# A change to a kernel

A Trainium2 kernel in raw Bass. Each change is traced through the code before it is run; then its result is given, and at the end why.

## The inputs

From the reference program:

~~~python
D_MODEL = 1024
BATCH = 1
SEQ = 512
DEPTH = 2
DEC_BATCH = 1
DEC_SEQ = 64
PAST_LEN = 1024
CHUNK = 64
HEAD_DIM = 64
A_HEADS = 4
A_WIDTH = A_HEADS * HEAD_DIM
A_BAND_CHUNKS = 8
A_WINDOW = A_BAND_CHUNKS * CHUNK
REL_MAX = 128
REL_SIZE = REL_MAX + CHUNK
B_HEADS = 8
B_WIDTH = B_HEADS * HEAD_DIM
Q_BLOCK = 128
C_GROUPS = 4
C_GROUP_W = 64
C_WIDTH = C_GROUPS * C_GROUP_W
C_CHUNK = 128
N_BRANCH = 3
P_TOTAL = 3 * A_WIDTH + 3 * B_WIDTH + B_HEADS + 2 * C_WIDTH + N_BRANCH * D_MODEL
D_FF = 2752
FFN_RES = 0.5
N_MOD = 9
RMS_EPS = 1e-6
NEG_INF = -1e30
FORGET_BIAS_INIT = 3.0
kernel_name = "hybrid_streaming_encoder_step"
_drawn_inputs = setup_inputs
def setup_inputs(seed: int = 0) -> dict:
    key = jax.random.key(seed)
    ks = jax.random.split(key, 26)
    def nrm(k, shape, s=1.0):
        return jax.random.normal(k, shape, jnp.float32) * s
    a_rows = min(A_WINDOW, PAST_LEN)
    return {
        "x_prompt": nrm(ks[0], (BATCH, SEQ, D_MODEL)),
        "x_sample": nrm(ks[1], (DEC_BATCH, DEC_SEQ, D_MODEL)),
        "c_prompt": nrm(ks[2], (BATCH, D_MODEL)),
        "c_sample": nrm(ks[3], (DEC_BATCH, D_MODEL)),
        "cache_a_k": nrm(ks[4], (DEPTH, DEC_BATCH, a_rows, A_HEADS, HEAD_DIM)),
        "cache_a_v": nrm(ks[5], (DEPTH, DEC_BATCH, a_rows, A_HEADS, HEAD_DIM)),
        "cache_b_k": nrm(ks[6], (DEPTH, DEC_BATCH, PAST_LEN, B_HEADS, HEAD_DIM)),
        "cache_b_v": nrm(ks[7], (DEPTH, DEC_BATCH, PAST_LEN, B_HEADS, HEAD_DIM)),
        "cache_b_logf": jax.nn.log_sigmoid(FORGET_BIAS_INIT + nrm(ks[8], (DEPTH, DEC_BATCH, PAST_LEN, B_HEADS))),
        "w_ada": nrm(ks[9], (DEPTH, D_MODEL, N_MOD * D_MODEL), 0.5 * D_MODEL ** -0.5),
        "b_ada": nrm(ks[10], (DEPTH, N_MOD * D_MODEL), 0.02),
        "norm_g": 1.0 + nrm(ks[11], (DEPTH, 6, D_MODEL), 0.01),
        "ffn_w1": nrm(ks[12], (DEPTH, 2, D_MODEL, 2 * D_FF), D_MODEL ** -0.5),
        "ffn_w2": nrm(ks[13], (DEPTH, 2, D_FF, D_MODEL), D_FF ** -0.5),
        "w_in": nrm(ks[14], (DEPTH, D_MODEL, P_TOTAL), D_MODEL ** -0.5),
        "b_forget": FORGET_BIAS_INIT + nrm(ks[15], (DEPTH, B_HEADS), 0.1),
        "b_gate": nrm(ks[16], (DEPTH, N_BRANCH * D_MODEL), 0.02),
        "a_rel_bias": nrm(ks[17], (DEPTH, A_HEADS, REL_SIZE), 0.5),
        "c_vnorm_g": 1.0 + nrm(ks[18], (DEPTH, C_WIDTH), 0.01),
        "c_spatial_w": nrm(ks[19], (DEPTH, C_GROUPS, C_CHUNK, C_CHUNK), C_CHUNK ** -0.5),
        "c_spatial_b": 1.0 + nrm(ks[20], (DEPTH, C_GROUPS, C_CHUNK), 0.1),
        "w_br_a": nrm(ks[21], (DEPTH, A_WIDTH, D_MODEL), A_WIDTH ** -0.5),
        "w_br_b": nrm(ks[22], (DEPTH, B_WIDTH, D_MODEL), B_WIDTH ** -0.5),
        "w_br_c": nrm(ks[23], (DEPTH, C_WIDTH, D_MODEL), C_WIDTH ** -0.5),
        "w_out": nrm(ks[24], (DEPTH, D_MODEL, D_MODEL), D_MODEL ** -0.5),
    }
def setup_inputs(seed=0):
    import zlib
    import numpy as np
    out = dict(_drawn_inputs(seed))
    spreads = {}
    factors = {'cache_b_logf': 46.388,
     'norm_g': 5.156,
     'b_gate': 8.0,
     'a_rel_bias': 3.011,
     'c_vnorm_g': 22.884,
     'cache_b_v': 3.444,
     'b_forget': 4.128}
    for name, (base, spread) in spreads.items():
        noise = np.random.default_rng([zlib.crc32(name.encode()), seed]).standard_normal(out[name].shape)
        drawn = base * np.exp(spread * noise) if base else spread * noise
        out[name] = jnp.asarray(drawn.astype(out[name].dtype))
    for name, factor in factors.items():
        out[name] = (out[name] * factor).astype(out[name].dtype)
    return out
~~~

## The kernel

This version passes the check below. Parts that the changes do not touch are left out, as marked.

~~~python
import numpy as np
import concourse.bass as bass
from concourse import mybir
F32 = mybir.dt.float32
F32R = mybir.dt.float32r
ACT = mybir.ActivationFunctionType
ALU = mybir.AluOpType
AXX = mybir.AxisListType.X
P = 128
D_MODEL = 1024
SEQ = 512
DEC = 64
TOK = SEQ + DEC
HALF = TOK // 2
DEPTH = 2
# ... lines 16 to 23 left out
KD = D_MODEL // P
# ... lines 25 to 41 left out
NCONST, NMASK = 2, 3
IDENT, ONES = range(NCONST)
# ... lines 44 to 56 left out
          ("f1b", F1_CHUNKS), ("f2b", KF)]
GROUPS = [("f1a", KF - 1, KF - 1), ("f2a", KD // 2, KD // 2), ("tri", 2 * NP + 1, NP + 1), ("uc", 1, 1),
          ("gate", 3 * KD, 3 * KD), ("out", 4, 3), ("f1b", KF - 1, KF - 1), ("f2b", KD // 2, KD // 2)]
N_MODS = DEPTH * N_MOD
FIRST_MODS = (1, 0)
RING_FROM = 2 * KD
ADA_PART = {(0, "a"): (16, 64), (0, "b"): (64, 96), (1, "a"): (96, 144), (1, "b"): (144, 144)}
ADA_COLS = 256
def running(counts):
    at, base = [0] * (len(counts[0]) - 1), {}
    for name, *n in counts:
        base[name] = tuple(at)
        at = [x + y for x, y in zip(at, n)]
    return base, tuple(at)
CHUNK_AT, (CHUNK_N,) = running(CHUNKS)
GROUP_AT, GROUP_N = running(GROUPS)
TOTAL = DEPTH * CHUNK_N
def chunk(l, ph, i):
    return l * CHUNK_N + CHUNK_AT[ph][0] + i
F1_SLOTS = KF - 2
def ada_slot(l, ab, s):
    a, b = ADA_PART[l, ab]
    return range(min(b, a + 2 * s), min(b, a + 2 * s + 2))
def f2_tiles(o):
    return range(o * KF, (o + 1) * KF)
def f2_count(l, ab, o):
    inside = [u for u in range(KD) if f2_tiles(u)[-1] % CHUNK_TILES != CHUNK_TILES - 1]
    return (2 * l + (ab == "b")) * len(inside) + sum(u <= o for u in inside)
BOTH = (0, 1)
# ... lines 86 to 92 stand in the diff
OUT_HALVED = (KD - 3, KD - 2, KD - 1)
OUT_PIECES = [(o, BOTH) for o in range(KD - 3)] + [(o, (b,)) for b in BOTH for o in OUT_HALVED]
PIECES = (F2_PIECES, OUT_PIECES, F2_PIECES)
PIECE_AT = (0, len(F2_PIECES), len(F2_PIECES) + len(OUT_PIECES))
N_PIECES = sum(len(x) for x in PIECES)
HALVES_AT = (0, 1, 1 + len(OUT_HALVED))
N_HALVES = 2 + len(OUT_HALVED)
MIX_AT = SLOTS - 1
TAIL_AT = SLOTS - 2
H_GROUPS = ((0, 1), (1, 2), (2, 4), (4, 6), (6, 8))
OUT_H = ((0, 4), (4, 6), (6, 8))
def pieces(j, b=None):
    want = BOTH if b is None else (b,)
    return [p for p, (_, halves) in enumerate(PIECES[j]) if halves == want]
def y_pair(j, o):
    if j == 1 and o == KD - 3:
        return 2, 0
    return o % 2, o // 2 - (j == 1 and o == KD - 1)
def last_piece(j, b):
    return PIECE_AT[j] + pieces(j, b)[-1]
def columns(b):
    return slice(b * HALF, (b + 1) * HALF)
def moving(b):
    return columns(0) if b == 0 else slice(HALF, TOK + SH)
def spans(halves):
    all_spans = [(0, 0, slice(0, HALF)), (1, 0, slice(HALF, SEQ)), (1, 1, slice(SEQ, TOK))]
    return [s for s in all_spans if s[0] in halves]
def is_last(l, j):
    return l == DEPTH - 1 and j == 2
# ... lines 122 to 125 left out
        self.sem = nc.alloc_semaphore(name)
        self.per_layer, self.slots, self.step = per_layer, slots, step
    def done(self, l, n):
        return (l * self.per_layer + n + 1) * self.step + self.slots
# ... lines 130 to 149 left out
    done, end = STAGE_ENDS[st - 1] if st else LEAD, st * TRI + (part + 1) * KD
# ... lines 151 to 180 left out
def build_program(nc, ins, outs):
# ... lines 182 to 212 left out
    const = sb("const", [P, NCONST, P])
# ... lines 214 to 229 left out
    sq_h = sb("sq_h", [P, KD, TOK], at=big + 5 * TOK * 4)
# ... lines 231 to 279 left out
    ps = nc.alloc_psum_tensor("ps", [P, 8, 512], F32)
    pair = [ps[:, 2 * p:2 * p + 2, 0:HALF] for p in range(4)]
# ... lines 282 to 295 left out
    def two(ap):
        return ap.rearrange("p (b n) -> p b n", b=2)
    S = lambda *a, **k: Signal(nc, *a, **k)
# ... lines 299 to 303 left out
    first_full = [S(f"first_full{s}", 0, step=16) for s in range(4)]
    first_used = S("first_used", 0)
    ada_full = [S(f"ada_full{s}", 0, step=16) for s in (0, 1)]
    ada_used = S("ada_used", 0)
    ada_copied = S("ada_copied", 0)
    ada_turned = S("ada_turned", 0)
    ada_added = S("ada_added", 0)
    f2_done = S("f2_done", 0)
    alt_taken = S("alt_taken", 2)
    prod_hi = S("prod_hi", 2 * KF + KD)
    prod_lo = S("prod_lo", 2 * KF + KD)
    hid_ready = S("hid_ready", 2 * KF)
    merged = S("merged", KD)
    start_sq = S("start_sq", 0)
    start_summed = S("start_summed", 0)
    start_taken = S("start_taken", 0)
    start_stat = S("start_stat", 0)
    start_est = S("start_est", 0)
    start_folded = S("start_folded", 0)
    start_shift = S("start_shift", 0)
    post_ready = S("post_ready", 3)
    shift_high = S("shift_high", 3, 1)
    y_half = S("y_half", N_HALVES)
    sq_ready = S("sq_ready", N_PIECES)
    z_half = S("z_half", 3)
    y_added = S("y_added", N_PIECES, 2)
    sum_y_ready = S("sum_y_ready", 6)
    est_ready = S("est_ready", 6)
    h_ready = S("h_ready", 6 * len(H_GROUPS))
# ... lines 333 to 340 stand in the diff
    raw_taken = S("raw_taken", 1)
    sil_ready = S("sil_ready", 2 * KF)
    g_scaled = S("g_scaled", 4)
    tail_made = S("tail_made", 2)
    tail_in = S("tail_in", 2, step=32)
    q_scaled = S("q_scaled", NP)
    v_scaled = S("v_scaled", NP)
    sig_ready = S("sig_ready", 3 * KD)
    cond_in = S("cond_in", 0, step=16)
    h_in = S("h_in", 0, step=16)
    start_in = S("start_in", 0, step=16)
    small_in = S("small_in", 0, step=16)
    roll_out = S("roll_out", 2, step=16)
    mix_in = S("mix_in", 7, step=16)
    cond_ready = S("cond_ready", 1)
    eps_ready = S("eps_ready", 1)
    nxt_full = S("nxt_full", 3)
    logits_turned = S("logits_turned", 1)
    f_neg = S("f_neg", 1)
    f_exp = S("f_exp", 1)
    f_sums_in = S("f_sums_in", 1)
    f_sums = S("f_sums", 1)
    f_rows_ready = S("f_rows_ready", 1)
    vc_turned = S("vc_turned", 1)
    vc_copied = S("vc_copied", 1)
    vc_ready = S("vc_ready", 1)
    mixed = S("mixed", 1)
    mix_ready = S("mix_ready", 1)
    strip_in = S("strip_in", A_PAIRS, step=16)
# ... lines 370 to 396 left out
    def x_index(n, b, k):
        return (n * 2 + b) * KD + k
    def h_index(j, b, k):
        return (j * 2 + b) * len(H_GROUPS) + next(i for i, (k0, k1) in enumerate(H_GROUPS) if k0 <= k < k1)
# ... lines 401 to 411 left out
    def _(sp):
        sp.dma_start(cond[:, :, :], ins["cond"]).then_inc(cond_in.sem, 16)
        sp.dma_start(h[:, :, :], ins["x"]).then_inc(h_in.sem, 16)
        for name, dst in (("const", const[:, :, :]), ("b_ada", ada_all[:, :, :])):
# ... lines 416 to 474 left out
        for b in BOTH:
            for k0, k1 in OUT_H:
                sp.wait_ge(h_ready.sem, h_ready.done(DEPTH - 1, h_index(2, b, k1 - 1)))
                sp.dma_start(outs["h"][:, k0:k1, columns(b)], h[:, k0:k1, columns(b)]).then_inc(out_h.sem, 16)
    @block.tensor
    def _(pe):
        credits(pe, [prob_turned, o_summed])
        mm, turn_in = nc.tensor.matmul, nc.tensor.transpose
        def split_tile(out, c, t, hi, lo, cols, first, last, halves=BOTH):
            s = c % SLOTS
            wh, wl = w_hi[:, s, t * P:(t + 1) * P], w_lo[:, s, t * P:(t + 1) * P]
            for n, (w, xx) in enumerate(((wh, hi), (wh, lo), (wl, hi))):
                for b in halves[::-1] if cols is columns and n == 1 else halves:
                    width = cols(b).stop - cols(b).start
                    r = mm(ps[:, 2 * out + b, 0:width], w, xx[:, cols(b)],
                           start=first and n == 0, stop=last and n == 2)
            return r
        def tail_tile(out, c, t, halves):
            s, k = c % SLOTS, KF - 1
            for w in (w_hi, w_lo):
                for b in halves:
                    r = mm(ps[:, 2 * out + b, 0:HALF], w[:, s, t * P:(t + 1) * P], hid_hi[:, k, columns(b)],
                           start=False, stop=w is w_lo)
            return r
        def chunk_ready(c):
            pe.wait_ge(lo_ready.sem, lo_ready.done(0, c))
        def pair_free(l, ph, p, i):
            pe.wait_ge(acc_free[p].sem, acc_free[p].free(l, GROUP_AT[ph][p] + i))
        def whole_chunk(l, ph, i, p, group, hi, lo, cols, gate=None):
            c = chunk(l, ph, i)
            chunk_ready(c)
            pair_free(l, ph, p, group)
            for t in range(KD):
                if gate is not None:
                    gate(t)
                r = split_tile(p, c, t, hi[:, t, :], lo[:, t, :], cols, t == 0, t == KD - 1)
            r.then_inc(chunk_done.sem, 1)
        def x_half(l, ph, s, k, b):
            return split_tile(s, chunk(l, ph, s), k, x_hi[:, k, :], x_lo[:, k, :], moving, k == 0, k == KD - 1, (b,))
# ... lines 514 to 528 stand in the diff
        def first_group(l, ph, n):
            j = (l, n - 1) if n else (l - 1, 2)
            first = (l, n) == (0, 0)
            def some(b, group, ks):
                for k in ks:
                    pe.wait_ge(x_ready.sem, x_ready.done(l, x_index(n, b, k)))
                    for s in group:
                        r = x_half(l, ph, s, k, b)
                        if b and k == KD - 1:
                            r.then_inc(chunk_done.sem, 1)
            for s in (0, 1):
                chunk_ready(chunk(l, ph, s))
            some(0, (0, 1), (0, 1))
            chunk_ready(chunk(l, ph, 2))
            some(0, (2,), (0, 1))
# ... lines 544 to 553 stand in the diff
            for s in (0, 1):
# ... lines 555 to 562 stand in the diff
                for b in BOTH:
                    for n in range(BANDS):
                        r = mm(start_ps[n * BAND:(n + 1) * BAND, b, :], const[:, ONES, 0:BAND],
                               sq_in[:, k0 + n, columns(b)], start=k0 == 0, stop=k0 > 0)
            r.then_inc(start_summed.sem, 1)
        def start_sum():
            pe.wait_ge(start_taken.sem, start_taken.done(0, 0))
            for b in BOTH:
                r = mm(start_ps[:, b, :], const[:, ONES, :], start_bands[:, columns(b)], start=True, stop=True)
            r.then_inc(start_stat.sem, 1)
        def ada_slice(n, w, out):
            k = n % KD
            for j in range(4):
                r = mm(out[32 * j:32 * j + 32, :], cond_s[:, 2 * k:2 * k + 32], w[:, j * ADA_COLS:(j + 1) * ADA_COLS],
                       start=k == 0, stop=k == KD - 1)
            return r
        def first_ada(m):
            for n in range(m * KD, m * KD + KD):
                if n == FIRST_MODS[0] * KD + KD // 2:
                    start_sum()
                if n % (KD // 2) == 0:
                    half = first_full[n // (KD // 2)]
                    pe.wait_ge(half.sem, half.done(0, 0))
                r = ada_slice(n, ada_first[:, n, :], first_ps)
            r.then_inc(first_used.sem, 1)
            ada_turn_in(FIRST_MODS.index(m), first_turn[m])
        def ada_piece(n):
            m, k = divmod(n, KD)
            pe.wait_ge(ada_full[n % 2].sem, ada_full[n % 2].done(0, (n - RING_FROM) // 2))
            if k == 0:
                pe.wait_ge(ada_copied.sem, ada_copied.done(0, m - 1))
            ada_slice(n, ada_w[:, n % 2, :], ada_ps).then_inc(ada_used.sem, 1)
        def ada_turn_in(n, out):
            pe.wait_ge(ada_copied.sem, ada_copied.done(0, n))
            for q in (0, 1):
                r = turn_in(out[:, q * P:(q + 1) * P], ada_sum[:, q * P:(q + 1) * P], const[:, IDENT, :])
# ... lines 599 to 604 left out
        def ffn(l, ab, n):
# ... lines 606 to 619 left out
            for o in range(KD - 1):
                pair_free(l, ph, o % 2, o // 2)
                for t in f2_tiles(o):
# ... lines 623 to 627 left out
                    if k < KF - 1:
                        r = split_tile(o % 2, c, t % CHUNK_TILES, hid_hi[:, k, :], hid_lo[:, k, :], columns,
                                       k == 0, False)
                    else:
                        r = tail_tile(o % 2, c, t % CHUNK_TILES, BOTH)
# ... lines 633 to 639 left out
            for b in BOTH:
                for t in f2_tiles(o):
# ... lines 642 to 646 left out
                    if k < KF - 1:
                        r = split_tile(o % 2, c, t % CHUNK_TILES, hid_hi[:, k, :], hid_lo[:, k, :], columns,
# ... lines 649 to 657 left out
        def out_products(l):
            for i in range(KD - 3):
                whole_chunk(l, "out", i, *y_pair(1, i), m_hi, m_lo, columns,
                            gate=(lambda t: pe.wait_ge(prod_lo.sem, prod_lo.done(l, KF + t))) if i == 0 else None)
            for b in BOTH:
                for i in OUT_HALVED:
# ... lines 664 to 668 left out
                    for k in range(KD):
                        if b and i == KD - 3 and k == 5:
                            sum_of_y(l, 1, 0)
                        r = split_tile(p, c, k, m_hi[:, k, :], m_lo[:, k, :], columns, k == 0, k == KD - 1, (b,))
# ... lines 673 to 708 left out
        def before_pairs(l):
# ... lines 710 to 714 left out
            for t in range(NT):
                m = P if t < 4 else DEC
                r = turn_in(ps[0:m, 4, t * 8:t * 8 + 8], nxt[0:8, 2, t * P:t * P + m], const[0:8, IDENT, 0:8])
# ... lines 718 to 720 left out
            for t in range(NT):
                m = P if t < 4 else DEC
                for c in (0, 1):
                    at = (t % 2) * 256 + c * P
                    r = turn_in(ps[0:m, 5 + t // 2, at:at + P], nxt[:, c, t * P:t * P + m], const[:, IDENT, :])
# ... lines 726 to 728 left out
            mm(ps[0:B_HEADS, 4, 128:128 + DEC], logf[0:DEC, 4, :], mask[0:DEC, TRI_LE, 0:DEC],
               start=True, stop=True)
            pe.wait_ge(vc_copied.sem, vc_copied.done(l, 0))
            for t in range(4):
                o = ps[0:B_HEADS, 7, t * P:(t + 1) * P]
                mm(o, logf[:, t, :], mask[:, TRI_LE, :], start=True, stop=t == 0)
                if t:
                    mm(o, earlier_f[:, t, :], const[:, ONES, :], start=False, stop=True)
            for t in range(8):
                o = ps[0:B_HEADS, 5 + t // 4, (t % 4) * P:(t % 4 + 1) * P]
                r = mm(o, cache_f[:, t, :], mask[:, TRI_GT, :], start=True, stop=t == 7)
                if t < 7:
                    r = mm(o, later_f[:, t, :], const[:, ONES, :], start=False, stop=True)
# ... lines 742 to 745 left out
            for T in (0, 1):
                for hh in (0, 1):
                    g, rows = 2 * T + hh, slice(HD * hh, HD * hh + HD)
                    for n in range(4):
                        mm(ps[rows, 5 + T, n * P:(n + 1) * P], v_tok_c[:, n, g * HD:(g + 1) * HD],
                           w_mix[:, g, :], start=True, stop=True)
                    r = mm(ps[rows, 7, T * DEC:(T + 1) * DEC], v_tok_c[0:DEC, 4, g * HD:(g + 1) * HD],
# ... lines 753 to 755 left out
        def stage(l, st, cached, seg0, work):
            base = st * UNITS
            def scores(pair_no, e=0):
# ... lines 759 to 765 left out
                for hh in (0, 1):
# ... lines 767 to 772 left out
                    r = mm(out, q_st[rows, i * P:i * P + m], k, start=True, stop=True)
                    if i < 4 or hh:
                        r.then_inc(scores_ready.sem, 1)
            def turn(u):
# ... lines 777 to 780 left out
                if u // 2 == SAMPLE:
# ... lines 782 to 784 left out
                    for b, w in blocks:
                        at = b % S_PART * P
                        out = turned[0:w, at:at + P] if b < 2 * S_PART else turned_more
                        r = turn_in(out, prob[:, place(SU), b * P:b * P + w], const[:, IDENT, :])
                    r.then_inc(prob_turned.sem, 1)
                    return
                for b in range(nb):
                    w = min(P, nk - b * P)
                    out = turned[0:w, b * m:(b + 1) * m]
                    r = turn_in(out, prob[0:m, place(u), b * P:b * P + w], const[0:m, IDENT, 0:m])
                r.then_inc(prob_turned.sem, 1)
            def weigh(pair_no):
# ... lines 797 to 803 left out
                for b in range(nb):
                    w = min(P, nk - b * P)
                    for hh in (0, 1):
# ... lines 807 to 815 left out
                        r = mm(att_out[cols, 0:m], v, pt, start=b == 0, stop=b == nb - 1)
# ... lines 817 to 820 left out
            for t in range(NT):
                m = P if t < 4 else DEC
                out = turned[:, t * P:(t + 1) * P] if t < 4 else v_more
                r = turn_in(out, v_st[:, t * P:t * P + m], const[:, IDENT, :])
# ... lines 825 to 860 left out
        def merge(l):
            for m in range(KD):
# ... lines 863 to 873 left out
                for t0, t1, p, group in ((0, 2, 1, 1), (2, 6, 0, 2), (6, 8, 1, 2)):
                    pair_free(l, "gate", p, 3 * m + group)
                    for t in range(t0, t1):
                        r = split_tile(p, c, t, o_hi[:, t, :], o_lo[:, t, :], columns, t == t0, t == t1 - 1)
# ... lines 878 to 894 left out
    def _(act):
        credits(act, [prob_t_ready, acc_free[0]])
        A, copy = nc.scalar.activation, nc.scalar.copy
# ... lines 898 to 907 left out
        def ffn_up(l, ab):
# ... lines 909 to 915 left out
            else:
                act.preload_act_table(ACT.Silu)
                first_raw(l, ab)
                split_hi()
            for i in range(KF - 1):
                if i == 1:
                    split_hi()
                if i < 2:
                    act.wait_ge(g_scaled.sem, g_scaled.done(l, (ab == "b") * 2 + i))
                else:
                    split_hi()
                    act.wait_ge(acc_free[0].sem, acc_free[0].done(l, GROUP_AT[ph][0] + i - 1))
                for g, part in ((0, slice(0, SEQ)), (1, slice(SEQ, TOK))):
                    r = A(sil[:, i, part], sil[:, i, part], ACT.Silu, bias=c_col[:, 2 * (i % 2), g:g + 1])
                r.then_inc(sil_ready.sem, 1)
                act.wait_ge(hid_ready.sem, hid_ready.done(l, mine + i))
                copy(hid_hi[:, i, :], hid[:, i, :]).then_inc(prod_hi.sem, 1)
                if i > 1:
                    split_hi()
            split_hi()
            act.wait_ge(tail_in.sem, tail_in.done(l, ab == "b"))
            A(tail_gu[0:TAIL, :], tail_gu[0:TAIL, :], ACT.Silu)
            A(tail_ug[TAIL:P, :], tail_ug[TAIL:P, :], ACT.Silu).then_inc(sil_ready.sem, 1)
            act.wait_ge(hid_ready.sem, hid_ready.done(l, mine + KF - 1))
            copy(hid_hi[:, KF - 1, :], tail_hid[:, :]).then_inc(prod_hi.sem, 1)
        def first_raw(l, ab):
            ph = "f1" + ab
            for s, dst in ((1, hid[:, 0, :]), (0, sil[:, 0, :]), (2, sil[:, 1, :])):
                chunk_over(l, ph, s)
# ... lines 945 to 955 stand in the diff
            act.drain()
            A(rms[:, EST, :], rms[:, EST, :], ACT.Exp, scale=-0.5).then_inc(est_h_ready.sem, 1)
        def evict(l, j, p):
            o, halves = PIECES[j][p]
            n, out = PIECE_AT[j] + p, y_pair(j, o)[0]
            act.wait_ge(y_added.sem, y_added.free(l, n))
            if halves == BOTH:
                A(two(sq[:, n % 2, 0:TOK]), pair[out], ACT.Square).then_inc(sq_ready.sem, 1)
            else:
                A(sq[:, n % 2, columns(halves[0])], pair[out][:, halves[0], :], ACT.Square).then_inc(sq_ready.sem, 1)
            for b, g, part in spans(halves):
                r = A(z[:, o, part], pair[out][:, b, part.start - b * HALF:part.stop - b * HALF],
                      ACT.Identity, scale=post_gate[:, j, o, g:g + 1])
            if 1 in halves:
                if out < 2:
                    r.then_inc(acc_free[out].sem, 1)
            elif o == KD - 1:
                r.then_inc(z_half.sem, 1)
        def estimate(l, j, b):
            act.wait_ge(sum_y_ready.sem, sum_y_ready.done(l, 2 * j + b))
            A(rms[:, EST, columns(b)], sum_y[b], ACT.Ln, scale=1.0 / D_MODEL, bias=eps_t[:, 0:1])
            act.drain()
            A(rms[:, EST, columns(b)], rms[:, EST, columns(b)], ACT.Exp, scale=-0.5).then_inc(est_ready.sem, 1)
        def make_x(l, n, b, k):
            for _, g, part in spans((b,)):
                r = A(x_hi[:, k, part], h[:, k, part], ACT.Copy, scale=pre_scale[:, n, k, g:g + 1])
            r.then_inc(x_high.sem, 1)
        def square_h(l, j, b, k):
            A(sq_h[:, k, columns(b)], h[:, k, columns(b)], ACT.Square).then_inc(sq_h_ready.sem, 1)
# ... lines 985 to 994 left out
        def boundary(l, j, done):
            for b in BOTH:
# ... lines 997 to 1042 left out
            boundary(l, j, half)
        def out_down(l):
            def full(i):
                split_hi()
                chunk_over(l, "out", i)
            def half(b, i):
                if b == 0:
                    if i < KD - 1:
                        split_hi()
                    act.wait_ge(y_half.sem, y_half.done(l, HALVES_AT[1] + i - OUT_HALVED[0]))
                else:
                    chunk_over(l, "out", i)
            full_tiles(l, 1, full)
            boundary(l, 1, half)
        def start_estimate():
            for k in range(KD):
                A(sq_in[:, k, 0:TOK], h[:, k, :], ACT.Square).then_inc(start_sq.sem, 1)
            act.preload_act_table_set("natural_log_exp_and_others")
            act.wait_ge(start_summed.sem, start_summed.done(0, 0))
            A(two(start_bands[:, :]), start_ps, ACT.Copy, scale=1.0 / BAND).then_inc(start_taken.sem, 1)
            act.wait_ge(start_stat.sem, start_stat.done(0, 0))
            A(two(rms[:, EST, :]), start_ps, ACT.Ln, scale=1.0 / D_MODEL, bias=eps_t[:, 0:1])
            act.drain()
            A(rms[:, EST, :], rms[:, EST, :], ACT.Exp, scale=-0.5).then_inc(start_est.sem, 1)
        def before_pairs(l):
            for s in range(3):
                chunk_over(l, "tri", s)
                copy(c_col[:, s, :], shifted(s))
                r = copy(two(nxt[:, s, :]), pair[s])
                if s < 2:
# ... lines 1073 to 1080 stand in the diff
            act.wait_ge(f_neg.sem, f_neg.done(l, 0))
            A(fx[:, 2, :, :], fx[:, 1, :, :], ACT.Exp).then_inc(f_exp.sem, 1)
            act.wait_ge(vc_turned.sem, vc_turned.done(l, 0))
            for t in range(NT):
                m = P if t < 4 else DEC
                src = ps[0:m, 5 + t // 2, (t % 2) * 256:(t % 2) * 256 + 256]
                A(v_tok_c[0:m, t, :], src, ACT.Square, accum_out=c_stat[0:m, 0, t:t + 1])
            act.drain()
            for t in range(NT):
                m = P if t < 4 else DEC
                src = ps[0:m, 5 + t // 2, (t % 2) * 256:(t % 2) * 256 + 256]
                copy(v_tok_c[0:m, t, :], src)
            act.drain()
            A(c_stat[:, 1, :], c_stat[:, 0, :], ACT.Sqrt, scale=1.0 / 256, bias=eps_t[:, 0:1]
              ).then_inc(vc_copied.sem, 1)
            split_hi()
            split_hi()
            act.wait_ge(f_sums.sem, f_sums.done(l, 0))
            nc.scalar.mul(f_rows[:, 0:SEQ], ps[0:B_HEADS, 7, :], -1.0)
            copy(f_rows[:, SEQ:SEQ + PAST].rearrange("p (b n) -> p b n", b=2), ps[0:B_HEADS, 5:7, :])
            nc.scalar.mul(f_rows[:, SEQ + PAST:SEQ + SC], ps[0:B_HEADS, 4, 128:128 + DEC], -1.0
                          ).then_inc(f_rows_ready.sem, 1)
            take_v(l, 1)
            split_hi()
            stage_q(l, 0)
            act.preload_act_table(ACT.Exp)
            split_hi()
        def take_v(l, T):
            act.wait_ge(v_scaled.sem, v_scaled.done(l, T - 1))
            act.wait_ge(kv_free.sem, kv_free.free(l, T - 1))
            for g, part in ((0, slice(0, SEQ)), (1, slice(SEQ, TOK))):
                r = A(v_st[:, part], nxt[:, 2, part], ACT.Identity, bias=c_col[:, 5, g:g + 1])
            r.then_inc(v_staged.sem, 1)
        def stage_q(l, st):
            act.wait_ge(q_scaled.sem, q_scaled.done(l, st))
            for g, part in ((0, slice(0, SEQ)), (1, slice(SEQ, TOK))):
                r = A(q_st[:, part], nxt[:, 0, part], ACT.Identity, bias=c_col[:, 3, g:g + 1], scale=HD ** -0.5)
            r.then_inc(q_staged.sem, 1)
        def stage(l, st, cached, seg0, o_tile, last):
# ... lines 1120 to 1124 left out
            def expo(u):
# ... lines 1126 to 1128 left out
                A(prob[0:m, p, 0:nk], prob[0:m, p, 0:nk], ACT.Exp, scale=-1.0, bias=row[0:m, SHIFT, p:p + 1],
# ... lines 1130 to 1173 left out
        def merge(l):
            act.preload_act_table(ACT.Sigmoid)
            for m in range(KD):
                g0, g1 = GROUP_AT["gate"]
                for br, (s, group) in enumerate(((0, g0 + 3 * m), (1, g1 + 3 * m), (0, g0 + 3 * m + 1))):
# ... lines 1179 to 1181 left out
                    for g, part in ((0, slice(0, SEQ)), (1, slice(SEQ, TOK))):
                        r = A(sig[:, br, part], sig[:, br, part], ACT.Sigmoid, bias=c_col[:, br, g:g + 1])
# ... lines 1184 to 1189 left out
        A(cond_s[:, 0:2 * KD], cond[:, :, :].rearrange("p k g -> p (k g)"), ACT.Silu).then_inc(cond_ready.sem, 1)
# ... lines 1191 to 1195 left out
        for b in BOTH:
# ... lines 1197 to 1219 left out
    def _(dve):
# ... lines 1221 to 1231 left out
        def ffn_up(l, ab):
# ... lines 1233 to 1237 left out
            for i in range(KF - 1):
# ... lines 1239 to 1257 left out
                for g, part in ((0, slice(0, SEQ)), (1, slice(SEQ, TOK))):
                    r = V.scalar_tensor_tensor(out=hid[:, i, part], in0=hid[:, i, part],
                                               scalar=c_col[:, 2 * (i % 2) + 1, g:g + 1], in1=sil[:, i, part],
                                               op0=ALU.add, op1=ALU.mult)
# ... lines 1262 to 1272 left out
            for g, part in ((0, slice(0, SEQ)), (1, slice(SEQ, TOK))):
                r = V.tensor_scalar(tail_gu[:, part], tail_gu[:, part], c_col[:, 2 * (i % 2), g:g + 1], None, ALU.add)
# ... lines 1275 to 1282 left out
        def take(dst, p, c):
            V.tensor_tensor(two(dst), pair[p], two(r2[:, :]), ALU.mult)
            return V.tensor_copy(c_col[:, c, :], shifted(p))
        def add_y(l, j, p):
# ... lines 1287 to 1289 left out
            if halves == BOTH:
                total, more = two(acc_y[:, 0:TOK]), two(sq[:, n % 2, 0:TOK])
            else:
                total, more = acc_y[:, columns(halves[0])], sq[:, n % 2, columns(halves[0])]
            if o == 0:
                V.tensor_copy(total, more).then_inc(y_added.sem, 1)
            else:
                dve.wait_ge(y_added.sem, y_added.done(l, n - 1))
                V.tensor_tensor(total, total, more, ALU.add).then_inc(y_added.sem, 1)
# ... lines 1299 to 1311 left out
        def newton(out, est, var, total):
            V.scalar_tensor_tensor(out=var, in0=est, scalar=-0.5 / D_MODEL, in1=est, op0=ALU.mult, op1=ALU.mult)
            dve.drain()
            V.scalar_tensor_tensor(out=var, in0=total, scalar=D_MODEL * EPS, in1=var, op0=ALU.add, op1=ALU.mult)
            dve.drain()
            V.scalar_tensor_tensor(out=out, in0=var, scalar=1.5, in1=est, op0=ALU.add, op1=ALU.mult)
            dve.drain()
        def norm_of_y(l, j, b):
            cols = columns(b)
            dve.wait_ge(est_ready.sem, est_ready.done(l, 2 * j + b))
            newton(rms[:, R1, cols], rms[:, EST, cols], rms[:, VAR, cols], sum_y[b])
        def norm_of_h(l, j):
            dve.wait_ge(est_h_ready.sem, est_h_ready.done(l, j))
            newton(two(r2[:, :]), two(rms[:, EST, :]), two(rms[:, VAR, :]), pair[3])
            dve.sem_inc(norm_made.sem, 1)
        def new_h(l, j, b, i):
            k0, k1 = H_GROUPS[i]
            r1 = rms[:, R1:R1 + 1, columns(b)].to_broadcast((P, k1 - k0, HALF))
            V.tensor_tensor(z[:, k0:k1, columns(b)], z[:, k0:k1, columns(b)], r1, ALU.mult)
            dve.drain()
            V.tensor_tensor(h[:, k0:k1, columns(b)], h[:, k0:k1, columns(b)], z[:, k0:k1, columns(b)], ALU.add
                            ).then_inc(h_ready.sem, 1)
        def x_low(l, n, b, k):
            dve.wait_ge(x_high.sem, x_high.done(l, x_index(n, b, k)))
# ... lines 1336 to 1408 left out
        def start_rms():
            dve.wait_ge(start_est.sem, start_est.done(0, 0))
            newton(two(r2[:, :]), two(rms[:, EST, :]), two(rms[:, VAR, :]), start_ps)
        def ada_copy(src):
            V.tensor_copy(ada_sum[:, :], src).then_inc(ada_copied.sem, 1)
        def ada_add(m, n, src):
            dve.wait_ge(ada_turned.sem, ada_turned.done(0, n))
            mine = ada_all[:, m * KD:(m + 1) * KD, :].rearrange("p (j q) g -> p j q g", q=2)
            V.tensor_tensor(mine, src.rearrange("p (q j x) -> p j q x", q=2, j=4)[:, :, :, 0:2], mine, ALU.add
# ... lines 1418 to 1433 left out
        def fold_pre(l, n):
            for g in (0, 1):
                V.scalar_tensor_tensor(out=pre_scale[:, n, :, g], in0=modulation(l, 3 * n + 1, g), scalar=1.0,
                                       in1=norm_g[:, l, 2 * n, :], op0=ALU.add, op1=ALU.mult)
# ... lines 1438 to 1444 left out
        def forget(l):
# ... lines 1446 to 1454 left out
            V.tensor_tensor(x, x, bias, ALU.add)
# ... lines 1456 to 1460 left out
            V.tensor_scalar(z2, e, 2.0, None, ALU.add)
# ... lines 1462 to 1469 left out
            for odd in (15, 13, 11, 9, 7, 5, 3):
                dve.drain()
                V.scalar_tensor_tensor(out=pl, in0=pl, scalar=1.0 / odd, in1=z2, op0=ALU.add, op1=ALU.mult)
            dve.drain()
            V.scalar_tensor_tensor(out=pl, in0=pl, scalar=1.0, in1=z, op0=ALU.add, op1=ALU.mult)
            V.tensor_scalar(x, x, 0.0, None, ALU.min)
            dve.drain()
            V.scalar_tensor_tensor(out=logf[:, :, :], in0=pl, scalar=-2.0, in1=x, op0=ALU.mult, op1=ALU.add)
# ... lines 1478 to 1480 left out
            for t in range(2, 4):
                dve.drain()
                V.tensor_tensor(earlier_f[:, t, :], earlier_f[:, t - 1, :], logf[:, t - 1, :], ALU.add)
            for t in range(5, -1, -1):
                dve.drain()
                r = V.tensor_tensor(later_f[:, t, :], later_f[:, t + 1, :], cache_f[:, t + 1, :], ALU.add)
            r.then_inc(f_sums_in.sem, 1)
        def before_pairs(l):
            norm_of_h(l, 0)
            for group in ((2,), (0, 1)):
# ... lines 1491 to 1495 left out
                for s in group:
                    for g, part in ((0, slice(0, SEQ)), (1, slice(SEQ, TOK))):
                        V.tensor_scalar(nxt[:, s, part], nxt[:, s, part], c_col[:, s, g:g + 1], None, ALU.add)
# ... lines 1499 to 1520 left out
            for T in (0, 1):
                V.tensor_tensor(c_mix[:, T, 0:SEQ].rearrange("p (t n) -> p t n", t=4),
                                ps[:, 5 + T, :].rearrange("p (t n) -> p t n", t=4),
                                c_bias[:, T:T + 1, :].to_broadcast((P, 4, P)), ALU.add)
                r = V.tensor_tensor(c_mix[:, T, SEQ:TOK], ps[:, 7, T * DEC:(T + 1) * DEC], c_bias[:, T, 0:DEC],
                                    ALU.add)
# ... lines 1527 to 1530 left out
        def take_q(l, T):
# ... lines 1532 to 1534 left out
            V.tensor_tensor(two(nxt[:, 0, :]), pair[0], two(r2[:, :]), ALU.mult)
# ... lines 1536 to 1554 left out
        def mix_u():
            dve.drain()
            for c in (0, 1):
                for g, part in ((0, slice(0, SEQ)), (1, slice(SEQ, TOK))):
                    V.scalar_tensor_tensor(out=nxt[:, c, part], in0=nxt[:, c, part], scalar=c_col[:, 6 + c, g:g + 1],
                                           in1=c_mix[:, c, part], op0=ALU.add, op1=ALU.mult)
            dve.drain()
            dve.sem_inc(oc_made.sem, 2)
        def stage_k(l, st):
# ... lines 1564 to 1566 left out
            for g, part in ((0, slice(0, SEQ)), (1, slice(SEQ, TOK))):
                r = V.tensor_scalar(k_st[:, part], nxt[:, 1, part], c_col[:, 4, g:g + 1], None, ALU.add)
            r.then_inc(k_staged.sem, 1)
        def stage(l, st, cached, seg0, o_tile, last):
            base = st * UNITS
            is_b = cached == PAST
            def logits(u):
# ... lines 1574 to 1583 left out
                if is_b and hh == 0:
                    causal = mask[:, CAUSAL:CAUSAL + 1, :].to_broadcast((P, 2, P))
                    V.tensor_tensor(own_decay[:, :, :], decay_p[:, :, i * P:i * P + P], causal, ALU.add)
# ... lines 1587 to 1589 left out
                for k0, k1 in ((0, nk - m), (nk - m, nk)) if is_b and nk > m else ((0, nk),):
                    if not is_b:
                        d = strip[:, hh, 512 - P * i:512 - P * i + nk]
                    elif k0 == nk - m:
# ... lines 1594 to 1596 left out
                    if k0:
                        dve.drain()
                    r = V.tensor_tensor_reduce(prob[:, p, k0:k1], score[hh][:, k0:k1], d, -1.0,
                                               shift if k0 else FAR, ALU.add, ALU.min, shift)
                r.then_inc(scores_taken.sem, 1)
            def sample_logits(p, own, segs):
                halves = [(hh, slice(hh * HD, hh * HD + HD)) for hh in (0, 1)]
                if is_b:
                    dve.wait_ge(decay_s_in.sem, decay_s_in.done(l, st))
                    for hh, rows in halves:
                        V.tensor_tensor(own_decay[rows, 0, 0:DEC], decay_s[rows, PAST:SC], mask[rows, CAUSAL, rows],
                                        ALU.add)
                    dve.drain()
                for e, (k0, k1) in enumerate(segs):
                    dve.wait_ge(scores_ready.sem, scores_ready.done(l, seg0 + segment(SU, e, cached)))
                    if k0:
                        dve.drain()
                    for hh, rows in ((0, slice(0, P)),) if is_b else halves:
                        if not is_b:
                            d = strip[rows, hh, k0 + hh * DEC:k1 + hh * DEC]
                        else:
                            d = own_decay[rows, 0, 0:DEC] if k0 == own else decay_s[rows, k0:k1]
                        shift = row[rows, SHIFT, p:p + 1]
                        r = V.tensor_tensor_reduce(prob[rows, p, k0:k1], score[e % 2][rows, 0:k1 - k0], d, -1.0,
                                                   shift if k0 else FAR, ALU.add, ALU.min, shift)
# ... lines 1622 to 1672 left out
        def merge(l):
            for m in range(KD):
                g0, g1 = GROUP_AT["gate"]
                for br, s in enumerate((0, 1, 0)):
# ... lines 1677 to 1680 left out
                    V.tensor_tensor(two(sig[:, br, :]), pair[p], two(r2[:, :]), ALU.mult)
                    V.tensor_scalar(c_col[:, br, :], shifted(p), b_gate[:, br, m:m + 1], None, ALU.add
# ... lines 1683 to 1688 left out
                V.tensor_tensor(two(msum[:, :]), two(sig[:, 0, :]), pair[1], ALU.mult).then_inc(acc_free[1].sem, 1)
                dve.wait_ge(sig_ready.sem, sig_ready.done(l, 3 * m + 1))
                dve.wait_ge(branch_done.sem, branch_done.done(l, 2 * m + 1))
                V.tensor_tensor(two(mtmp[:, :]), two(sig[:, 1, :]), pair[0], ALU.mult).then_inc(acc_free[0].sem, 1)
                dve.drain()
                V.tensor_tensor(msum[:, :], msum[:, :], mtmp[:, :], ALU.add)
# ... lines 1695 to 1697 left out
                V.tensor_tensor(two(mtmp[:, :]), two(sig[:, 2, :]), pair[1], ALU.mult).then_inc(acc_free[1].sem, 1)
                dve.drain()
                V.tensor_tensor(msum[:, :], msum[:, :], mtmp[:, :], ALU.add).then_inc(merged.sem, 1)
# ... lines 1701 to 1714 left out
        for b in BOTH:
# ... lines 1716 to 1739 left out
            ffn_up(l, "b")
            ffn_down(l, "b", 2)
    @block.gpsimd
    def _(pool):
        pool.sem_inc(kv_free.sem, kv_free.slots)
        def dma(dst, src, signal):
            nc.gpsimd.dma_start(dst, src).then_inc(signal.sem, 16)
        def row_of(name, index):
            return ins[name][index:index + 1, :, :].rearrange("a p n -> (a p) n")
        def ada_load(l, ab, s):
            for n in ada_slot(l, ab, s):
                if n >= RING_FROM + 2:
                    pool.wait_ge(ada_used.sem, ada_used.done(0, n - 2 - RING_FROM))
                else:
                    pool.wait_ge(first_full[1].sem, first_full[1].done(0, 0))
                dma(ada_w[:, n % 2, :], row_of("ada", n), ada_full[n % 2])
        def ada_loads(l, ab):
            for s in range(F1_SLOTS + KD):
                ada_load(l, ab, s)
        def caches(l, ab, index):
            n = PAST if ab == "b" else A_WIN
            dma(cache_k[:, 0:n], row_of("ck_" + ab, index), ck_in)
            dma(cache_v[:, 0:n // P, :].rearrange("p t n -> p (t n)"), row_of("cv_" + ab, index), cv_in)
        def strip_rows(l, a):
            dma(strip[:, :, :].rearrange("p a n -> p (a n)"), row_of("strip", l * A_PAIRS + a), strip_in)
        def decay_rows(l, b, dst, c0, c1, signal):
            src = scratch[l:l + 1, b * 2:b * 2 + 2, c0:c1].rearrange("a h n -> (a h) n")
            dma(dst[:, :, :], src.partition_broadcast(P), signal)
        def sample_decay_rows(l, b):
# ... lines 1769 to 1774 stand in the diff
                logf[:, :, :].rearrange("p t h -> p (t h)"), out_small)
            pool.wait_ge(f_rows_ready.sem, f_rows_ready.done(l, 0))
            dma(scratch[l:l + 1, :, :].rearrange("a h n -> (a h) n"), f_rows[:, :], rows_out)
            pool.wait_ge(vc_ready.sem, vc_ready.done(l, 0))
            dma(outs["vc"][l:l + 1, :, :].rearrange("a p n -> (a p) n"), v_tok_c[0:DEC, 4, :], out_small)
            pool.wait_ge(rows_out.sem, rows_out.done(l, 0))
            decay_rows(l, 0, decay_p, 0, SEQ, decay_p_in)
            pool.wait_ge(mixed.sem, mixed.done(l, 0))
            pool.wait_ge(out_small.sem, out_small.done(l, 1))
            sample_decay_rows(l, 0)
        def stage(l, st, k_tile, v_tile, after):
            for staged, src, t in ((k_staged, k_st, k_tile), (v_staged, v_st, v_tile)):
                pool.wait_ge(staged.sem, staged.done(l, st))
                dma(outs["kv"][l:l + 1, :, t:t + 1, :].rearrange("a p t n -> (a p) (t n)"), src[:, :],
                    out_kv)
            pool.wait_ge(out_kv.sem, out_kv.done(l, 2 * st + 1))
            pool.sem_inc(kv_free.sem, 1)
            if after is None:
                return
            pool.wait_ge(o_summed.sem, o_summed.done(l, st * TWINS + SAMPLE))
            if after == "b":
                seen = st * SEGS_B + last_of_unit(SU, PAST)
                pool.wait_ge(scores_taken.sem, scores_taken.done(l, seen))
                caches(l, "b", l * B_PAIRS + st + 1)
                sample_decay_rows(l, st + 1)
            else:
                caches(l, "a", l * A_PAIRS + st + 1 - B_PAIRS)
            pool.wait_ge(scores_taken.sem, scores_taken.done(l, last_segment(st)))
            if after == "b":
                decay_rows(l, st + 1, decay_p, 0, SEQ, decay_p_in)
            else:
# ... lines 1806 to 1818 stand in the diff
        pool.wait_ge(roll_out.sem, roll_out.done(DEPTH - 1, 1))
    block_ctx.__exit__(None, None, None)
def constants():
    j, k = np.arange(P)[:, None], np.arange(P)[None, :]
    out = np.zeros((P, NCONST, P), np.float32)
    out[:, IDENT] = j == k
    out[:, ONES] = 1.0
    mask = np.zeros((P, NMASK, P), np.float32)
    mask[:, TRI_GT] = j > k
    mask[:, TRI_LE] = j <= k
    mask[:, CAUSAL] = np.where(k > j, np.float32(NEG), np.float32(0))
    return out, mask
def tiles(w, k_tiles, chunks):
    n, rows, cols = w.shape
    kt = k_tiles // chunks
    w = w.reshape(n, chunks, kt, P, cols // P, P)
    return np.ascontiguousarray(w.transpose(0, 4, 1, 3, 2, 5)).reshape(n * (cols // P) * chunks, P, kt * P)
def layout(v):
    f = {k: np.asarray(x) for k, x in v.items()}
    g = {}
    x = np.concatenate([f["x_prompt"][0], f["x_sample"][0]], 0).T
    g["x"] = x.reshape(KD, P, TOK).transpose(1, 0, 2)
    c = np.concatenate([f["c_prompt"], f["c_sample"]], 0).T
    g["cond"] = c.reshape(KD, P, 2).transpose(1, 0, 2)
    g["const"], g["mask"] = constants()
    ada = f["w_ada"].reshape(DEPTH, KD, P, N_MOD, D_MODEL).transpose(0, 3, 1, 2, 4)
    g["ada"] = ada.reshape(N_MODS * KD, P, D_MODEL)
    g["b_ada"] = np.repeat(f["b_ada"].reshape(DEPTH * N_ADA, P, 1), 2, axis=2).transpose(1, 0, 2)
    g["norm_g"] = f["norm_g"].reshape(DEPTH, 6 * KD, P).transpose(0, 2, 1)
    w1 = f["ffn_w1"].reshape(DEPTH * 2, D_MODEL, 2, D_FF)
# ... lines 1849 to 1864 left out
    for first, heads in ((3 * A_HEADS * HD, B_HEADS), (0, A_HEADS)):
        for pr in range(heads // 2):
            triples += [column_tile(first + part * heads * HD + pr * P) for part in range(3)]
# ... lines 1868 to 1887 left out
    for ab, heads, n in (("a", A_HEADS, A_WIN), ("b", B_HEADS, PAST)):
# ... lines 1889 to 1912 left out
    def sample(t, heads, before=None):
# ... lines 1914 to 1923 left out
~~~

## The check

Each version is built for the chip and then run in the instruction-level simulator with its race detector on. The run must end, and the outputs must be finite and agree with the reference within bounds. A version can fail by a data race, a semaphore race, a deadlock, NaN or inf, wrong values, a read of memory that it has not written, or a refusal by the build. The simulator fills memory that was never written with NaN and refuses most reads of bytes that still belong to an earlier tile. The race detector takes semaphore waits and drains, with what follows from them, as order. Queue order serves between TensorE's matmuls and transposes, except in the row-tile case below; on another engine it does not order a compute instruction's write after an earlier compute instruction's read, whatever the distance. It also counts as data races, when nothing orders them, two engines on one PSUM bank and 32-partition quadrant, reads included; two matmuls from different row tiles of one tiling mode into one bank and quadrant; and two Pool instructions in which different Q7 cores both read or both write the same 16 partitions, the cores being counted from each operand's start partition. A wait on an engine's compute instruction covers its earlier compute instructions. Most reads of SBUF or PSUM bytes last written under another tensor's name are refused, padding included.

## Change 1, to the kernel above

~~~diff
--- before.py
+++ after.py
@@ -86,7 +86,7 @@
 F2_PIECES = [(o, BOTH) for o in range(KD - 1)] + [(KD - 1, (0,)), (KD - 1, (1,))]
 BANDS = 4
 BAND = P // BANDS
-LATE_SUMS = {1: (0, BANDS), 5: (1, 0), 7: (1, BANDS)}
+ADDS = 2 * (KD - 1)
 BANDS_AT = 2
 TURN_F_AT, TURN_V_AT = KD + 1, KD + 4
 SQUARES = ({3: (0, 1, 2, 3), 5: (4, 5), 7: (6, 7)}, {1: (0, 1), 3: (2, 3), 5: (4, 5), 7: (6, 7)})
@@ -333,8 +333,7 @@
     x_high = S("x_high", 6 * KD)
     x_ready = S("x_ready", 6 * KD)
     sq_h_ready = S("sq_h_ready", 6 * KD)
-    bands_ready = S("bands_ready", 3)
-    bands_taken = S("bands_taken", 3)
+    sq_h_added = S("sq_h_added", 3 * ADDS)
     sum_h_ready = S("sum_h_ready", 3)
     est_h_ready = S("est_h_ready", 3)
     norm_made = S("norm_made", 3)
@@ -514,15 +513,8 @@
         def sum_of_y(l, j, b):
             pe.wait_ge(y_added.sem, y_added.done(l, last_piece(j, b)))
             mm(sum_y[b], const[:, ONES, :], acc_y[:, columns(b)], start=True, stop=True).then_inc(sum_y_ready.sem, 1)
-        def bands_of_h(l, j, b, k0):
-            pe.wait_ge(sq_h_ready.sem, sq_h_ready.done(l, x_index(j, b, k0 + BANDS - 1)))
-            for n in range(BANDS):
-                r = mm(pair[3][n * BAND:(n + 1) * BAND, b, :], const[:, ONES, 0:BAND], sq_h[:, k0 + n, columns(b)],
-                       start=k0 == 0, stop=k0 > 0)
-            if b and k0:
-                r.then_inc(bands_ready.sem, 1)
         def sum_of_h(l, j):
-            pe.wait_ge(bands_taken.sem, bands_taken.done(l, j))
+            pe.wait_ge(sq_h_added.sem, sq_h_added.done(l, (j + 1) * ADDS - 1))
             for b in BOTH:
                 r = mm(pair[3][:, b, :], const[:, ONES, :], sq_h[:, 0, columns(b)], start=True, stop=True)
             r.then_inc(sum_h_ready.sem, 1)
@@ -544,10 +536,7 @@
             some(0, (0, 1, 2), (2,))
             if not first:
                 sum_of_y(*j, 1)
-            some(0, (0, 1, 2), (3, 4, 5))
-            if not first:
-                bands_of_h(*j, 0, 0)
-            some(0, (0, 1, 2), (6, 7))
+            some(0, (0, 1, 2), (3, 4, 5, 6, 7))
             if first:
                 first_ada(FIRST_MODS[1])
                 pe.wait_ge(start_shift.sem, start_shift.done(0, 0))
@@ -555,8 +544,6 @@
                 pair_free(l, ph, s, 0)
             for k in range(KD):
                 some(1, (0, 1, 2), (k,))
-                if not first and k in LATE_SUMS:
-                    bands_of_h(*j, *LATE_SUMS[k])
         def start_squares():
             for k0 in (0, BANDS):
                 pe.wait_ge(start_sq.sem, start_sq.done(0, k0 + BANDS - 1))
@@ -945,11 +932,6 @@
                 copy(c_col[:, s, :], shifted(s))
                 r = copy(two(dst), pair[s])
                 r.then_inc(acc_free[s].sem if s < 2 else alt_taken.sem, 1)
-                if s == 1 and (l or ab == "b"):
-                    take_bands(*((l, 1) if ab == "b" else (l - 1, 2)))
-        def take_bands(l, j):
-            act.wait_ge(bands_ready.sem, bands_ready.done(l, j))
-            A(two(sq_h[:, 0, :]), pair[3], ACT.Copy, scale=1.0 / BAND).then_inc(bands_taken.sem, 1)
         def estimate_h(l, j):
             act.wait_ge(sum_h_ready.sem, sum_h_ready.done(l, j))
             A(two(rms[:, EST, :]), pair[3], ACT.Ln, scale=1.0 / D_MODEL, bias=eps_t[:, 0:1])
@@ -1073,8 +1055,6 @@
                     r.then_inc(acc_free[s].sem, 1)
                 else:
                     r.then_inc(raw_taken.sem, 1)
-                if s == 0:
-                    take_bands(l, 0)
             estimate_h(l, 0)
             split_hi()
             act.preload_act_table(ACT.Exp)
@@ -1769,6 +1749,17 @@
             for hh in (0, 1):
                 src = scratch[l:l + 1, b * 2 + hh:b * 2 + hh + 1, SEQ:SEQ + SC].rearrange("a h n -> (a h) n")
                 dma(decay_s[hh * HD:hh * HD + HD, :], src.rearrange("h n -> (h n)").partition_broadcast(HD), decay_s_in)
+        def add_squares(l, j):
+            n = j * ADDS
+            for b in BOTH:
+                total = sq_h[:, 0, columns(b)]
+                for k in range(1, KD):
+                    pool.wait_ge(sq_h_ready.sem, sq_h_ready.done(l, x_index(j, b, k)))
+                    if k > 1:
+                        pool.wait_ge(sq_h_added.sem, sq_h_added.done(l, n - 1))
+                    nc.gpsimd.tensor_tensor(total, total, sq_h[:, k, columns(b)], ALU.add
+                                            ).then_inc(sq_h_added.sem, 1)
+                    n += 1
         def mixer_outputs(l):
             pool.wait_ge(f_sums_in.sem, f_sums_in.done(l, 0))
             dma(outs["logf"][l:l + 1, :, :].rearrange("a p n -> (a p) n"),
@@ -1806,13 +1797,17 @@
                 strip_rows(l, st + 1 - B_PAIRS)
         for l in range(DEPTH):
             ada_loads(l, "a")
+            add_squares(l, 0)
             mixer_outputs(l)
             for b in range(B_PAIRS - 1):
                 stage(l, b, b + 4, b + 8, "b")
             stage(l, B_PAIRS - 1, B_PAIRS + 3, B_PAIRS + 7, "a")
             stage(l, B_PAIRS, 0, 2, "a")
             stage(l, B_PAIRS + 1, 1, 3, None)
+            add_squares(l, 1)
             ada_loads(l, "b")
+            if l < DEPTH - 1:
+                add_squares(l, 2)
         pool.wait_ge(out_h.sem, 2 * len(OUT_H) * 16)
         pool.wait_ge(out_kv.sem, DEPTH * out_kv.per_layer * 16)
         pool.wait_ge(out_small.sem, out_small.done(DEPTH - 1, 1))
~~~

### Trace

1. The diff in order.
 - `LATE_SUMS` becomes `ADDS = 2 * (KD - 1)`, which is 14.
 - Signals `bands_ready` and `bands_taken` go; `sq_h_added` (3*14 = 42 per layer) comes.
 - `bands_of_h` on TensorE goes; `sum_of_h` waits on `sq_h_added`.
 - `first_group` loses its calls to `bands_of_h`; the k loop (3,4,5),(6,7) is merged.
 - `take_bands` on ScalarE goes, with its calls in `first_raw` and `before_pairs`.
 - Pool gains `add_squares`, which folds `sq_h[:, 1..7]` into `sq_h[:, 0]` per half.
 - Pool's main loop calls it for j = 0, 1 and (layer 0 only) 2.

2. Counts. `done(l, n)` is l*42+n+1. For l=0, j=0, n runs 0..13 and the sum waits for (0+1)*14-1 = 13, value 14. For j=1, n is 14..27 and the wait is 28. For j=2, n is 28..41 and the wait is 42. Layer 1 starts at 42: its j=0 waits for 56 and j=1 for 70. Layer 1 never runs j=2, and `first_group` refers to `(l - 1, 2)`, so no reader wants it. Layer 0 contributes its full 42, so the layer-1 bases hold. One engine increments the semaphore, so no two engines race on it.

3. Inside `add_squares`. First trip b=0, k=1: it waits `x_index(0,0,1)` = 1, value 2, so squares k=0 and k=1 have finished: ScalarE is a strict FIFO and k=0 is presumably issued first (the order of the `square_h` calls stands in left-out lines; `SQUARES` lists k upwards). Middle trip k=4: it waits square 4, then `sq_h_added.done(l, n - 1)` with n=3, value 3, so the add for k=3 has landed before `total` is read again. Last trip b=1, k=7, n=13: square index 15, then value 13. The expected first-trip gap is b=1, k=1 (n=7), which has no wait on the previous add. Does it touch the same bytes? Its total is columns 288..575, against 0..287 for b=0, and its input tile uses the same half, so nothing is shared. The wait at k=2 for value 8 covers both earlier adds.

4. Are the Q7 cores a hazard? The Trainium skill says consecutive Pool instructions are not a barrier between the eight cores. Every operand here spans all 128 partitions from partition 0, so core k handles partitions 16k..16k+15 in all of them, and dependent adds are semaphore-ordered as well. The operands are in SBUF, so the ban on Pool reaching PSUM is not met. The in-place `tensor_tensor` with `ALU.add` is an ordinary elementwise form.

5. ScalarE writing beside Pool. While Pool adds half 0, ScalarE may square half 1 of tiles 0..7. These are disjoint columns. Within half 0, Pool writes tile 0 only after ScalarE has written it, and reads tile k after its wait. At the next boundary ScalarE rewrites all of `sq_h`. Does it follow Pool's reads and the TensorE read? `estimate_h` on ScalarE waits `sum_h_ready`, TensorE raised that after waiting the 14th add, and that wait covers Pool's earlier adds. The chain closes. Pool's next first add writes tile 0 after that new square, hence also after the old TensorE read.

6. PSUM. `sum_of_h` writes `pair[3]`, banks 6 and 7, now with no earlier band groups. The declaration of `sum_y` is left out; taking it as `pair[3]`, could its readers still be running? ScalarE's `estimate` and VectorE's `newton` read it before `new_h` raises `h_ready`; ScalarE's squares of that half follow `h_ready`; Pool follows the squares through index 15; TensorE follows Pool. Both halves are covered, because the 14th add needs b=1. The sum has `start=True, stop=True` on full rows, so no stale bits from removed bands matter. With the column-tiled matmuls of `bands_of_h` gone, the flags become simpler.

7. Values. Old: each band of 32 rows held the column total of tiles n and n+4; scaled by 1/32 and summed over 128 partitions it gave the whole total. New: eight tiles are added elementwise in fp32, then ones sum them over partitions. The same number results, and `estimate_h` and `newton` keep their scale.

8. Deadlock on Pool's queue. `add_squares(l, 0)` follows `ada_loads(l, "a")`. F1_SLOTS is 20 (KF = 22), so 28 slots exist; part (0,"a") holds pieces 16..63, 24 slots, all consumable inside the up and early down phase, before the boundary squares. Part (0,"b"), 64..95, now starts after `add_squares(0, 1)`. Does anything before that boundary need pieces from 64 up? Modulation 8 is the first (64/8), and it serves j=2's post gate, which comes later. Mods 9..11 serve the next layer's first stage and are loaded before `add_squares(0, 2)`. The squares wait on `h_ready`, not on any later Pool work. `mixer_outputs` begins with `f_sums_in`, which comes after `norm_of_h(l, 0)`, and that needs the adds just before it: the order agrees. The last `stage` with `after` None ends on its own output DMAs and does not need the next boundary.

9. What waits went with the removed blocks? `take_bands` made ScalarE wait for every `bands_of_h` read of `sq_h` before the copies into `sil[:, 0]` and `sil[:, 1]` in `first_raw`, and before `nxt[:, 1]` and `nxt[:, 2]` in `before_pairs`. Now these copies may run while Pool still reads `sq_h`. Do those bytes overlap? `sq_h` lies at `big + 5*TOK*4`, tiles 5..12 of the area. The addresses of `sil`, `hid` and `nxt` are left out. The old code read `sq_h[:, 0]` in `sum_of_h` with nothing to hold off the later copies, so tile 5 was already clear of them; and `hid[:, 0]` was written with the last b=1 band matmuls possibly pending, since `chunk_done` fired before them. The offset of five tiles also fits a prefix kept for early evictions. No printed line shows an overlap of tiles 6..12. All further writes to `hid` or `hid_hi` need `r2`, which follows `estimate_h`, hence the adds.

10. Neighbours. `first_group` now issues half 0's k=3..7 with no wait between; `x_ready` still gates each. TensorE's wait for Pool in `sum_of_h` stands in left-out placement, but Pool needs nothing from TensorE past the boundary. ScalarE reaches `estimate_h` later as before. The total of semaphores falls by one.

11. Weighing. Counts, order of adds, PSUM reuse and the Pool queue all close. The riskiest new access is Pool's late read of `sq_h[:, 1..7]` beside early evictions; its order against the next squares closes with `pe.wait_ge(sq_h_added.sem, sq_h_added.done(l, (j + 1) * ADDS - 1))`, while against `sil` and `nxt` it rests on unseen addresses. The forecast is a pass, with a data race through that overlay as the alternative.

Verdict before the run: it passes the check (chance of passing: 66 in 100).

### Result

The version passed the check. It also gave the right result on a Trainium2 chip.

## Why change 1 passed

A near version deadlocked:

~~~text
DeadlockException: Deadlock detected!
simulate(): machine quiescent with 23 timeline(s) still parked — deadlock:
  core 0 I-24130: parked on SemWait { wait: SyncWait { sync_type: semaphore, id: 108, ant_name: Some("acc_free0"), wait_mode: sem_ge_imm, wait_value: Some(71), wait_reg: None }, receive_overhead_ns: 8 }
  core 0 I-27879: parked on SemWait { wait: SyncWait { sync_type: semaphore, id: 107, ant_name: Some("chunk_done"), wait_mode: sem_ge_imm, wait_value: Some(135), wait_reg: None }, receive_overhead_ns: 7 }
[cut]
~~~

From that version to this one:

~~~diff
--- before.py
+++ after.py
@@ -1806,7 +1806,7 @@
             stage(l, B_PAIRS + 1, 1, 3, None)
             add_squares(l, 1)
+            ada_loads(l, "b")
             if l < DEPTH - 1:
                 add_squares(l, 2)
-            ada_loads(l, "b")
         pool.wait_ge(out_h.sem, 2 * len(OUT_H) * 16)
         pool.wait_ge(out_kv.sem, DEPTH * out_kv.per_layer * 16)
~~~

The risky place is Pool's queue order in layer 0: `ada_loads(l, "b")` stands before `add_squares(l, 2)`. `ADA_PART[(0, "b")]` is pieces 64 to 95, modulations 8 to 11, consumed by `ada_piece` during the second FFN. Piece 64 makes TensorE wait on `ada_full[0]` for index (64 - 16) // 2 = 24. `add_squares(0, 2)` waits on squares of the h that this FFN produces.

The near version put those adds first. Pool then waited for the FFN's end, while TensorE waited for a piece behind Pool's wait. The rule comes from the code: each engine issues its stream in order, so a wait holds up every later load.

The message fits but, being cut, does not name the pair. Layer 0's pair-0 groups before `f1b` number 21 + 4 + 13 + 1 + 24 + 4 = 67, so `acc_free0` at 71 likely falls in the early `f1b` groups (the credits are left out). `chunk_done` at 135 is another victim. Pool's and TensorE's own parked waits are likely in the cut part.

In the passing version all 32 pieces can load first, paced by `ada_used`, and none waits on j = 2 squares. Layer 1's "b" range is empty. The adds themselves are ordered by `sq_h_ready` and `sq_h_added`, and `sum_of_h` waits for the last.

The trace in hindsight. The forecast was right. Step 8 decided it: it placed modulation 8 in the second FFN, found pieces 64 to 95 loaded before `add_squares(0, 2)`, and checked what the squares wait on. It did not spell out the cycle that the opposite order would make. Step 9 rested on left-out addresses of `sil`, `hid` and `nxt`; the run reported no race there, which settles that doubt for the simulator's schedule and detector. Step 6 took `sum_y` as `pair[3]` with its declaration left out, and step 3 presumed the order of the `square_h` calls.

To carry over. When compute that waits on a phase's result is added to an engine's queue that also issues loads, check that every load this phase consumes stands earlier in that queue. Here that means the `ada` pieces of the second FFN before the adds of its squares.
